# A change to a kernel

A Trainium2 kernel in Tile. Each change is traced through the code before it is run; then its result is given, and at the end why.

## The inputs

From the reference program:

~~~python
D_MODEL = 1024
BATCH = 1
SEQ = 512
DEPTH = 2
DEC_BATCH = 1
DEC_SEQ = 32
PAST_LEN = 256
CHUNK = 64
N_META = 16
N_MIXERS = 2
N_GLA_LAYERS = (DEPTH + 1) // 2
N_MLA_LAYERS = DEPTH // 2
D_FF = 2816
RMS_EPS = 1e-6
GLA_HEADS = 4
GLA_KEY_DIM = D_MODEL // 2
GLA_VALUE_DIM = D_MODEL
GLA_DK = GLA_KEY_DIM // GLA_HEADS
GLA_DV = GLA_VALUE_DIM // GLA_HEADS
GLA_GATE_RANK = 16
GLA_GATE_NORMALIZER = 16.0
GLA_BLOCK = CHUNK
GLA_IN_DIM = 2 * GLA_KEY_DIM + 2 * GLA_VALUE_DIM + GLA_GATE_RANK
MLA_HEADS = 8
MLA_Q_RANK = 384
MLA_KV_RANK = 256
MLA_NOPE = 128
MLA_ROPE = 64
MLA_V = 128
MLA_DOWN_DIM = MLA_Q_RANK + MLA_KV_RANK + MLA_ROPE
ROPE_THETA = 10000.0
Q_BLOCK = 128
kernel_name = "hybrid_gla_mla_macaron_stream_step"
~~~

The reference program's inputs, by name, type and shape:

~~~text
x_prompt: float32 [1, 512, 1024]
x_sample: float32 [1, 32, 1024]
state_gla: float32 [1, 1, 4, 128, 256]
cache_mla_latent: float32 [1, 1, 256, 256]
cache_mla_rope: float32 [1, 1, 256, 64]
meta_tokens: float32 [16, 1024]
ffn1_norm: float32 [2, 1024]
ffn1_w_gate: float32 [2, 1024, 2816]
ffn1_w_up: float32 [2, 1024, 2816]
ffn1_w_down: float32 [2, 2816, 1024]
mix_norm: float32 [2, 1024]
gla_w_in: float32 [1, 1024, 3088]
gla_w_gate_up: float32 [1, 16, 512]
gla_b_gate: float32 [1, 512]
gla_head_norm: float32 [1, 256]
gla_w_out: float32 [1, 1024, 1024]
mla_w_down: float32 [1, 1024, 704]
mla_q_norm: float32 [1, 384]
mla_w_uq: float32 [1, 384, 1536]
mla_kv_norm: float32 [1, 256]
mla_w_uk: float32 [1, 256, 8, 128]
mla_w_uv: float32 [1, 256, 8, 128]
mla_w_out: float32 [1, 1024, 1024]
ffn2_norm: float32 [2, 1024]
ffn2_w_gate: float32 [2, 1024, 2816]
ffn2_w_up: float32 [2, 1024, 2816]
ffn2_w_down: float32 [2, 2816, 1024]
final_norm: float32 [1024]
~~~

## The kernel

This version passes the check below. Parts that the changes do not touch are left out, as marked.

~~~python
from contextlib import ExitStack
from functools import partial
import numpy as np
import concourse.bass as bass
import concourse.tile as tile
from concourse import mybir
from concourse._compat import with_exitstack
F32 = mybir.dt.float32
F32R = mybir.dt.float32r
I32 = mybir.dt.int32
AF = mybir.ActivationFunctionType
ALU = mybir.AluOpType
AX = mybir.AxisListType
PSUM = bass.MemoryType.PSUM
P = 128
D = 1024
ND = D // P
SEQ, LS, META, PAST, CHUNK = 512, 32, 16, 256, 64
T = SEQ + LS + META
TQ = SEQ + LS
KP = META + SEQ
KPAD = KP + 48
KS = PAST + LS
D_FF = 2816
FT = D_FF // P
GROUPS = ((0, 2), (2, 6), (6, 10), (10, 14), (14, 22))
GH, MH = 4, 8
GATE = 16
EPS = 1e-6
HALF_T = ((0, T // 2), (T // 2, T))
HALF_Q = ((0, TQ // 2), (TQ // 2, TQ))
SCALE = (128 + 64) ** -0.5
NEG = -3.0e38
RSQ_MAGIC = float(0x5F3759DF - 2**22 - 2**30)
NORM_COLS = {}
# ... lines 36 to 40 left out
NCOLS = _c
V_COLS = (256 + GATE, 256, 256, 256)
V_PARTS = ((3, 3, 2), (4, 4), (4, 4), (4, 4))
def weight_plan():
    plan = []
    def ffn(i, l):
        for gi, (f0, f1) in enumerate(GROUPS):
            for f in range(f0, f1):
                plan.append((("g", i, l, f), 8))
                plan.append((("u", i, l, f), 8))
            for m in range(ND):
                plan.append((("d", i, l, gi, m), f1 - f0))
# ... lines 53 to 72 left out
    off, where = 0, {}
    for key, nb in plan:
# ... lines 75 to 78 left out
PLAN, WSIZE = weight_plan()
class Normed(list):
    def __init__(self, net, name, halves):
        self.net, self.w0, self.halves, self.y = net, NORM_COLS[name], halves, None
        self.squared, self.scaled = [0, 0], [False, False]
    def parts(self, m, hf):
        net, nc = self.net, self.net.nc
        c = slice(*self.halves[hf])
        if not self:
            self.extend((net.xtile(), net.xtile()) for _ in range(ND))
            self.y = net.np_.tile([P, T], F32, name="yn", tag="yn")
        hm, w = net.h[:, m, c], net.nv[:, self.w0 + m:self.w0 + m + 1]
        hi, lo = self[m]
        nc.scalar.activation(hi[:, c], hm, AF.Copy, scale=w)
        nc.vector.scalar_tensor_tensor(lo[:, c], hm, w, hi[:, c].bitcast(F32), op0=ALU.mult, op1=ALU.subtract)
    def square(self, hf):
        c0, c1 = self.halves[hf]
        m = self.squared[hf]
        self.net.square(self.net.h[:, m, c0:c1], c1 - c0, hf, m == 0)
        self.squared[hf] += 1
    def __call__(self, m, hf):
        self.parts(m, hf)
        self.square(hf)
    def scale(self, hf):
        c = slice(*self.halves[hf])
        if not self.scaled[hf]:
            while self.squared[hf] < ND:
                self.square(hf)
            self.net.nc.scalar.copy(self.y[:, c], self.net.roots(hf, c.stop - c.start, D)())
            self.scaled[hf] = True
        return self.y[:, c]
class Quads(Normed):
    SETS = (("b11", "b21"), ("t5",), ("t6", "b22", "t7", "t4"))
    ORDER = [(m, hf) for i in range(4) for hf in (0, 1) for m in (i, 4 + i)]
    def __init__(self, net, name, halves, pool, tmp):
        super().__init__(net, name, halves)
        self.pool, self.tmp = pool, tmp
        self.count, self.ahead, self.left = 0, 0, []
        self.n = halves[0][1]
        self.sets, self.kept, self.made = None, {}, set()
        self.lazy, self.early, self.finish = False, [], {}
    def place(self, op, i):
        if self.sets is None:
            self.sets = {}
            for ops in self.SETS:
                k = len(ops)
                tiles = [self.pool.tile([P, 2, k, 280], F32R, name="x", tag=f"x{k}", bufs=4) for _ in range(4)]
                for j, o in enumerate(ops):
                    self.sets[o] = j, tiles
            self.y = self.net.np_.tile([P, T], F32, name="yn", tag="yn")
        j, tiles = self.sets[op]
        return tiles[i][:, 0, j, :self.n], tiles[i][:, 1, j, :self.n]
    def operand(self, op):
        if self.lazy and op not in self.made:
            self.make(op)
        return [self.place(op, i) for i in range(4)]
    def weight(self, m):
        return self.net.nv[:, self.w0 + m:self.w0 + m + 1]
    def piece(self, m, hf):
        return self.net.h[:, m, slice(*self.halves[hf])]
    def scaled_parts(self, op, i, m):
        nc = self.net.nc
        hi, lo = self.place(op, i)
        h, w = self.piece(m, 0), self.weight(m)
        nc.scalar.activation(hi, h, AF.Copy, scale=w)
        nc.vector.scalar_tensor_tensor(lo, h, w, hi.bitcast(F32), op0=ALU.mult, op1=ALU.subtract)
    def parts(self, m, hf):
# ... lines 146 to 150 left out
        elif m < 4:
            b12, t5 = (self.tmp.tile([P, 280], F32, name=x, tag=x, bufs=2)[:, :n] for x in ("b12", "t5"))
# ... lines 153 to 156 left out
        else:
            b12, t5 = self.kept.pop(i)
            q = self.tmp.tile([P, 4, 280], F32, name="q", tag="q", bufs=2)
# ... lines 160 to 167 left out
    def square(self, m):
        net, nc = self.net, self.net.nc
        c1 = self.halves[1][1]
        sq = self.tmp.tile([P, T], F32, name="sq2", tag="sq2", bufs=2)
        nc.scalar.activation(sq[:, :c1], net.h[:, m, :c1], AF.Square)
        for hf, (a, b) in enumerate(self.halves):
            if m == 0:
                net.accs[hf] = net.np_.tile([P, 280], F32, name="acc", tag="acc")
                nc.vector.tensor_copy(net.accs[hf][:, :b - a], sq[:, a:b])
            else:
                acc = net.accs[hf][:, :b - a]
                nc.vector.tensor_tensor(acc, acc, sq[:, a:b], op=ALU.add)
    def __call__(self, m, hf):
        self.parts(m, hf)
        if hf == 1:
            self.square(m)
        self.count += 1
        if self.count == self.ahead:
            self.left = [self.net.first_weights(*self.ffn, q) for q in range(2)]
    def make(self, op):
# ... lines 188 to 193 left out
        for i in range(4):
# ... lines 195 to 206 left out
            elif op == "t4":
                v.scalar_tensor_tensor(t6, self.piece(4 + i, 0), self.weight(4 + i), t6, op0=ALU.mult, op1=ALU.add)
                net.split(*self.place("t4", i), t6)
            elif op == "b22":
                net.split(*self.place("b22", i), b22)
        self.made.add(op)
    def roots(self, hf):
        c0, c1 = self.halves[hf]
        if self.lazy:
            for m in range(ND):
                Normed.square(self, hf)
        self.finish[hf] = self.net.roots(hf, c1 - c0, D)
    def scale(self, hf):
        c0, c1 = self.halves[hf]
        if not self.scaled[hf]:
            self.net.nc.scalar.copy(self.y[:, c0:c1], self.finish[hf]())
            self.scaled[hf] = True
        return self.y[:, c0:c1]
class Pools:
    def __init__(self, tc, side):
        self.tc, self.side, self.es = tc, side, ExitStack()
    def __call__(self, name, bufs=1):
        return self.es.enter_context(self.tc.tile_pool(name=name, bufs=bufs, side=self.side, reuse_waits="tile"))
    def close(self):
        self.es.close()
class Net:
    def __init__(self, ctx, tc, a):
        self.tc, self.nc, self.a, self.ctx = tc, tc.nc, a, ctx
        E = lambda **k: ctx.enter_context(tc.tile_pool(**k))
        self.g = E(name="g", bufs=1)
        self.w = E(name="w", bufs=4)
        self.xp = None
        self.np_ = E(name="np", bufs=2)
        self.banks, self.ps = None, None
        nc = self.nc
        self.h = self.g.tile([P, ND, T], F32, name="h")
        self.nv = self.g.tile([P, NCOLS], F32, name="nv")
        self.ident = self.g.tile([P, P], F32, name="ident")
        self.ones = self.g.tile([P, P], F32, name="ones")
# ... lines 246 to 248 left out
    def psum(self, ffn):
        if self.banks:
            self.banks.close()
        else:
            self.ctx.callback(lambda: self.banks.close())
        self.banks = ExitStack()
        self.ps = self.banks.enter_context(self.tc.tile_pool(name="psf" if ffn else "psm", bufs=1, space=PSUM,
                                                             reuse_waits="tile"))
        self.bufs = dict(Y=2) if ffn else dict(ps=3, s=5)
    def bank(self, tag="ps"):
        if tag not in self.bufs:
            tag = "Y"
        return self.ps.tile([P, 512], F32, name=tag, tag=tag, bufs=self.bufs[tag])
    def bank2(self, tag):
        return self.ps.tile([P, 2, 512], F32, name=tag, tag=tag)
    def xtile(self):
        return self.xp.tile([P, T], F32R, name="x", tag="x")
    def split(self, hi, lo, src):
        self.nc.scalar.copy(hi, src)
        self.nc.vector.tensor_tensor(lo, src, hi.bitcast(F32), op=ALU.subtract)
    def load(self, key, pieces=1):
        if key in self.early:
            return self.early.pop(key)
        off, n = PLAN[key]
        raw = self.w.tile([P, 8 * P], F32, name="raw", tag="raw", bufs=2)
        hi = self.w.tile([P, 8, P], F32R, name="whi", tag="whi")
        lo = self.w.tile([P, 8, P], F32R, name="wlo", tag="wlo")
        self.nc.sync.dma_start(raw[:, :n], self.a["W"][off:off + P * n].rearrange("(p c) -> p c", p=P))
        hf, lf = (t.rearrange("p a b -> p (a b)") for t in (hi, lo))
        s = n // pieces
        for j in range(0, n, s):
            self.split(hf[:, j:j + s], lf[:, j:j + s], raw[:, j:j + s])
        return hi, lo
    def first_weights(self, i, l, q):
        raw = self.w.tile([P, 8 * P], F32, name="raw", tag="raw", bufs=2)
        self.quadrant(raw, i, l, 0, q)
        return self.whole(raw)
    def quadrant(self, t, i, l, f, q):
        for j, x in enumerate("gu"):
            off, n = PLAN[x, i, l, f + q // 2]
            src = self.a["W"][off:off + P * n].rearrange("(p k c) -> p k c", p=P, k=2)[:, q % 2]
            self.nc.sync.dma_start(t[:, 512 * j:512 * j + 512], src)
    def whole(self, src):
        hi = self.w.tile([P, 8, P], F32R, name="whi", tag="whi")
        lo = self.w.tile([P, 8, P], F32R, name="wlo", tag="wlo")
        self.split(*(t.rearrange("p a b -> p (a b)") for t in (hi, lo)), src)
        return hi, lo
    def prefetch(self, *keys):
        for key in keys:
            self.early[key] = self.load(key)
    def mm(self, out, w, b0, xs, cols, more=False):
        hi, lo = w
        c = slice(*cols)
        n = len(xs)
        f = partial(self.nc.tensor.matmul, out, skip_group_check=more)
        for k, (xh, xl) in enumerate(xs):
            f(hi[:, b0 + k, :], xh[:, c], start=not more and k == 0, stop=False)
            f(lo[:, b0 + k, :], xh[:, c], start=False, stop=False)
        for k, (xh, xl) in enumerate(xs):
            f(hi[:, b0 + k, :], xl[:, c], start=False, stop=k == n - 1)
    def mm3(self, out, a, b, first, last):
        pe = self.nc.tensor
        pe.matmul(out, a[0], b[0], start=first, stop=False)
        pe.matmul(out, a[1], b[0], start=False, stop=False)
        pe.matmul(out, a[0], b[1], start=False, stop=last)
    def square(self, src, n, half, first):
        nc = self.nc
        if first:
            acc = self.np_.tile([P, 280], F32, name="acc", tag="acc")
            self.accs[half] = acc
            nc.scalar.activation(acc[:, :n], src, AF.Square)
        else:
            acc = self.accs[half]
            sq = self.np_.tile([P, 280], F32, name="sq", tag="sq")
            nc.scalar.activation(sq[:, :n], src, AF.Square)
            nc.vector.tensor_tensor(acc[:, :n], acc[:, :n], sq[:, :n], op=ALU.add)
    def roots(self, half, n, dim):
# ... lines 326 to 328 left out
        first = (0, P, n - P)
        for j, c in enumerate(first):
            pe.matmul(s[:, j:j + 1], acc[:, c:c + P], self.ones[:, :1], start=True, stop=True)
        y, vh, t = (self.np_.tile([P, 3], F32, name=x, tag=x) for x in ("ry", "rv", "rt"))
        self.rsqrt(y, s[:, :3], vh, t, dim)
        def finish():
            out = self.bank("s")
            for j in (2, 0, 1):
                pe.transpose(out[:, first[j]:first[j] + P], y[:, j:j + 1].to_broadcast([P, P]), self.ident)
            return out[:, :n]
        return finish
    def rsqrt(self, y, s, vh, t, dim):
        v, act = self.nc.vector, self.nc.scalar
        v.tensor_scalar(vh, s, -0.5 / dim, -0.5 * EPS, op0=ALU.mult, op1=ALU.add)
        v.tensor_scalar(y.bitcast(I32), vh.bitcast(I32), -0.5, RSQ_MAGIC, op0=ALU.mult, op1=ALU.add)
        for _ in range(3):
            if y.shape[-1] > 3:
                act.activation(t, y, AF.Square)
            else:
                v.tensor_tensor(t, y, y, op=ALU.mult)
            v.tensor_tensor(t, t, vh, op=ALU.mult)
            v.scalar_tensor_tensor(y, t, 1.5, y, op0=ALU.add, op1=ALU.mult)
    def quads(self, i, l, f, raws, early, left):
        nc = self.nc
        def load(q):
            t = raws.tile([P, 8 * P], F32, name="fr", tag="fr")
            self.quadrant(t, i, l, f, q)
            return t
        r11 = load(0)
        if early:
            early.pop(0)()
        r12 = load(1)
        if early:
            early.pop(0)()
        add = lambda out, x, y: nc.vector.tensor_tensor(out, x, y, op=ALU.add)
        yield left.pop(0) if left else self.whole(r11)
        yield left.pop(0) if left else self.whole(r12)
        r21, r22 = load(2), load(3)
        s1 = raws.tile([P, 8 * P], F32, name="fr", tag="fr")
        add(s1, r21, r22)
        add(r21, r21, r11)
        add(r11, r11, s1)
        yield self.whole(r11)
        yield self.whole(s1)
        yield self.whole(r21)
        yield self.whole(r22)
        add(r12, r12, r11)
        yield self.whole(r12)
    def gate_up(self, i, l, f, xs, act, raws, tp, between):
# ... lines 378 to 382 left out
        def product(to, op, more=False):
            if xs.lazy and op in ("b11", "b21"):
                w, x = next(left), xs.operand(op)
            else:
                x, w = xs.operand(op), next(left)
            for j in range(2):
                self.mm(to[:, j, :n], w, 4 * j, x, (0, n), more)
        def gap():
            done.append(0)
            between(len(done))
        def copy(of, tag):
            r = tp.tile([P, 2, 280], F32, name="r", tag=tag, bufs=1)
            nc.scalar.copy(r[:, :, :n], of[:, :, :n])
            return r
        def finish(j, hf, bank, r, how):
            gu = tp.tile([P, 2, 280], F32, name="gu", tag="gu", bufs=2)
# ... lines 399 to 411 left out
        A = self.bank2("A")
# ... lines 413 to 415 left out
        C = self.bank2("C")
# ... lines 417 to 427 left out
        B = self.bank2("B")
# ... lines 429 to 438 left out
        D = self.bank2("C")
# ... lines 440 to 445 left out
    def down(self, i, l, gi, acts, halves, order, after=None):
        nc = self.nc
        L = {}
        def piece(m, hf):
            if m not in L:
                L[m] = self.load(("d", i, l, gi, m))
            c0, c1 = halves[hf]
            n, c = c1 - c0, slice(c0, c1)
            Y = self.bank()
            self.mm(Y[:, :n], L[m], 0, acts, halves[hf])
            nc.vector.scalar_tensor_tensor(self.h[:, m, c], Y[:, :n], 0.5, self.h[:, m, c], op0=ALU.mult, op1=ALU.add)
            if after is not None:
                after(m, hf)
        return [partial(piece, m, hf) for m, hf in order]
    def ffn(self, i, l, xs, halves, side, turn):
        ap, fw = Pools(self.tc, side), Pools(self.tc, side)
        acp = ap(f"act{i}{l}")
        if xs.lazy:
            free = [acp.tile([P, 2, T // 2], F32, name="xt", tag=f"a{x}{j}") for j in range(4, 8) for x in "hl"]
            xs.tmp = [t[:, k, :] for t in free for k in range(2)]
        raws, tp = fw(f"raw{i}{l}", 6), fw(f"tmp{i}{l}", 1)
        fill = []
        last = len(GROUPS) - 1
        for gi, (f0, f1) in enumerate(GROUPS):
            j0 = 4 * (gi % 2) if gi < last else 0
            acts = [(acp.tile([P, T], F32R, name=f"ah{j}", tag=f"ah{j}"),
                     acp.tile([P, T], F32R, name=f"al{j}", tag=f"al{j}")) for j in range(j0, j0 + 4 if gi == last else j0 + f1 - f0)]
            slots = [7 * min((f1 - f0) // 2, 2) - 1]
            def between(k):
                if slots[0] <= 0 or (slots[0] == 7 * min((f1 - f0) // 2, 2) - 1 and k < 2):
                    return
                for _ in range(-(-len(fill) // slots[0])):
                    fill.pop(0)()
                slots[0] -= 1
            for f in range(f0, f1, 2):
                if gi == last and f == f0 + 4:
                    assert not fill
                    acts += [(acp.tile([P, T], F32R, name=f"ah{j}", tag=f"ah{j}"),
                              acp.tile([P, T], F32R, name=f"al{j}", tag=f"al{j}")) for j in range(4, 8)]
                self.gate_up(i, l, f, xs, acts[f - f0:f - f0 + 2], raws, tp, between)
            assert not fill
            order = [(m, hf) for m in range(ND) for hf in (0, 1)]
            if gi < last:
                fill = self.down(i, l, gi, acts, halves, order)
        fw.close()
        after = turn()
        order = Quads.ORDER if isinstance(after, Quads) else (
            [(0, 0), (1, 0), (0, 1), (1, 1), (2, 0), (3, 0), (2, 1), (3, 1)] + [(m, hf) for hf in (0, 1) for m in range(4, 8)])
        for f in self.down(i, l, last, acts, halves, order, after):
            f()
        ap.close()
    def gla_constants(self, one):
        nc, a = self.nc, self.a
        mask = one.tile([P, T], F32, name="rmask")
        causal = one.tile([P, P], mybir.dt.uint32, name="causal")
        causs = one.tile([48, 48], mybir.dt.uint32, name="causs")
        wgu = one.tile([GATE, 512], F32, name="wgu")
        for t, name in ((wgu, "wgu"), (mask, "rmask"), (causal, "causal"), (causs, "causs")):
            nc.sync.dma_start(t, a[name])
        aTs = [one.tile([P, P], F32, name=f"aT{j}") for j in range(3)]
        aTq = [one.tile([48, 48], F32, name=f"aTq{j}") for j in range(2)]
        for t in aTs + aTq:
            nc.gpsimd.memset(t, 0.0)
        facs = [one.tile([P, 16], F32, name=f"fac{j}") for j in range(2)]
        for t in facs:
            nc.gpsimd.memset(t, 1.0)
        onec = one.tile([P, 1], F32, name="onec")
        nc.gpsimd.memset(onec, 1.0)
        return mask, causal, causs, wgu, aTs, aTq, facs, onec
    def gla(self, xs, begin, side):
        nc, tc, a = self.nc, self.tc, self.a
        nv = self.nv
        kept, gone = Pools(tc, side), Pools(tc, side)
        op = kept("glo", 8)
        mask, causal, causs, wgu, aTs, aTq, facs, onec = self.gla_constants(gone("gl1"))
        bg, hn = NORM_COLS["bg"], NORM_COLS["hn"]
        if True:
            one = gone("gl1b")
            two = gone("gl2", 2)
            gd = one.tile([GATE, T], F32, name="gd")
            yt = one.tile([P, 5], F32, name="yt")
            xt = one.tile([P, ND, 112], F32R, name="xt")
            gap = one.tile([P, ND, 16], F32, name="gap")
            nc.gpsimd.memset(gap, 0.0)
            nc.gpsimd.tensor_copy(xt[:, :, 48:64], gap)
            for k, (xh, xl) in enumerate(xs):
                nc.gpsimd.tensor_copy(xt[:, k, :48], xh[:, SEQ:].bitcast(F32))
                nc.gpsimd.tensor_copy(xt[:, k, 64:], xl[:, SEQ:].bitcast(F32))
            npair = 0
            outs = [None] * GH
            def wout(g):
                order = [(m, hf) for m in range(ND) for hf in (0, 1)]
                if g == 1:
                    gone.close()
                    after = begin()
                    order = Quads.ORDER
                L = {}
                for m, hf in order:
                    if m // 2 not in L:
                        L[m // 2] = self.load(("go", g, m // 2))
                    c0, c1 = HALF_T[hf]
                    Y = self.bank()
                    self.mm(Y[:, :c1 - c0], L[m // 2], 4 * (m % 2), outs[2 * g] + outs[2 * g + 1], (c0, c1))
                    nc.vector.tensor_tensor(self.h[:, m, c0:c1], Y[:, :c1 - c0], self.h[:, m, c0:c1], op=ALU.add)
                    if g == 1:
                        after(m, hf)
            def values(h):
                nv_ = V_COLS[h]
                wv = [self.load(("v", h, j)) for j in range(len(V_PARTS[h]))]
                if h == 0:
                    xs.scale(0)
                    xs.scale(1)
                ks = []
                for w, nk in zip(wv, V_PARTS[h]):
                    wh, wl = (t.rearrange("p a b -> p (a b)") for t in w)
                    ks.extend((wh[:, k * nv_:(k + 1) * nv_], wl[:, k * nv_:(k + 1) * nv_]) for k in range(nk))
                v = two.tile([P, 5, 256], F32, name="v")
                for i in (0, 1, 4, 2, 3) if h == 0 else (4, 0, 1, 2, 3):
                    c0 = i * P
                    c1 = min(c0 + P, T)
                    m = c1 - c0
                    V = self.bank()
                    y = yt[:m, i:i + 1]
                    if i < 4:
                        out = V[:, :nv_]
                        for (xh, xl), (wh, wl) in zip(xs, ks):
                            nc.tensor.matmul(out, xh[:, c0:c1], wh, start=wh is ks[0][0], stop=False)
                            nc.tensor.matmul(out, xl[:, c0:c1], wh, start=False, stop=False)
                        for (xh, xl), (wh, wl) in zip(xs, ks):
                            nc.tensor.matmul(out, xh[:, c0:c1], wl, start=False, stop=wl is ks[-1][1])
                    else:
                        out = V[:112, :nv_]
                        for j in range(2):
                            for k, w in enumerate(ks):
                                nc.tensor.matmul(out, xt[:, k, :], w[j], start=j == k == 0, stop=j == 1 and k == ND - 1)
                    if h == 0:
                        tr = self.bank("s")
                        nc.tensor.transpose(tr[:m, :P], xs.y[:, c0:c1], self.ident)
                        nc.scalar.copy(y, tr[:m, 0:1])
                        gt = two.tile([P, GATE], F32, name="gt")
                    pieces = [(v[:m, i, :], slice(0, 256))]
                    if h == 0:
                        pieces.append((gt[:m], slice(256, nv_)))
                    for dst, c in pieces:
                        if i < 4:
                            nc.scalar.activation(dst, V[:m, c], AF.Copy, scale=y)
                        else:
                            nc.scalar.activation(dst, V[64:112, c], AF.Copy, scale=y)
                            nc.vector.scalar_tensor_tensor(dst, V[:m, c], y, dst, op0=ALU.mult, op1=ALU.add)
                    if h == 0:
                        tr = self.bank("s")
                        nc.tensor.transpose(tr[:GATE, :m], gt[:m], self.ident[:m, :m])
                        nc.scalar.copy(gd[:, c0:c1], tr[:GATE, :m])
                return v
            def queries_keys(h):
                qg = two.tile([P, T], F32, name="qg")
                kg = two.tile([P, T], F32, name="kg")
                wq = self.load(("q", h))
                wk = self.load(("k", h))
                for w, dst, s in ((wq, qg, 128 ** -0.5), (wk, kg, 1.0)):
                    for c0, c1 in HALF_T:
                        Q = self.bank()
                        self.mm(Q[:, :c1 - c0], w, 0, xs, (c0, c1))
                        nc.vector.scalar_tensor_tensor(dst[:, c0:c1], Q[:, :c1 - c0], s, xs.y[:, c0:c1],
                                                       op0=ALU.mult, op1=ALU.mult)
                return qg, kg
            def gates(h):
                ab = one.tile([P, T], F32, name="ab")
                mn = one.tile([P, T], F32, name="mn")
                b = nv[:, bg + h:bg + h + 1]
                for c0, c1 in HALF_T:
                    Z = self.bank()
# ... lines 618 to 626 left out
                E1 = two.tile([P, T], F32, name="E1")
                E2 = mn
                E3 = one.tile([P, T], F32, name="E3")
# ... lines 630 to 642 left out
                elab = two.tile([P, 4, 1], F32, name="elab")
# ... lines 644 to 646 left out
            for h in range(GH):
                state = two.tile([P, 256], F32, name="state")
# ... lines 649 to 657 left out
                kd = two.tile([P, T], F32, name="kd")
# ... lines 659 to 663 left out
                qS = one.tile([P, T], F32, name="qS")
                nc.gpsimd.tensor_copy(qS[:, SEQ:TQ], qg[:, SEQ:TQ])
                nc.gpsimd.memset(qS[:, TQ:], 0.0)
                kS = one.tile([P, SEQ], F32, name="kS")
# ... lines 668 to 672 left out
                kts = one.tile([48, P], F32, name="kts")
# ... lines 674 to 676 left out
                kt = two.tile([P, 4, P], F32, name="kt")
# ... lines 678 to 682 left out
                ss = two.tile([P, 16], F32, name="ss")
                def head_norm(i, O, m):
                    junk = one.tile([P, 256], F32, name="junk")
                    nc.scalar.activation(junk[:m], O[:m, :256], AF.Square, accum_out=ss[:m, i:i + 1])
                    y = two.tile([P, 1], F32, name="yo", bufs=4)
                    t1 = two.tile([P, 1], F32, name="t1")
                    t2 = two.tile([P, 1], F32, name="t2")
                    self.rsqrt(y[:m], ss[:m, i:i + 1], t1[:m], t2[:m], 256)
                    o = two.tile([P, 256], F32, name="on", bufs=5)
                    nc.scalar.activation(o[:m], O[:m, :256], AF.Copy, scale=y[:m])
                    on.append(o)
                at = aTq[h % 2]
                A = self.bank("s")
                nc.tensor.matmul(A[:48, :48], kg[:, SEQ:T], qg[:, SEQ:T], start=True, stop=True)
                nc.vector.copy_predicated(at, causs, A[:48, :48])
                O = self.bank("s")
# ... lines 699 to 701 left out
                U = self.bank("s")
                nc.tensor.matmul(U[:, :256], kts[LS:48, :], v[LS:48, 4, :], start=True, stop=True)
                S = two.tile([P, 256], F32, name="S", bufs=3)
                nc.scalar.copy(S, U[:, :256])
                U = self.bank("s")
                nc.tensor.matmul(U[:, :256], kts[:LS, :], v[:LS, 4, :], start=True, stop=True)
                Sn = one.tile([P, 256], F32, name="Sn")
                nc.vector.scalar_tensor_tensor(Sn, state, E1[:, TQ - 1:TQ], U[:, :256], op0=ALU.mult, op1=ALU.add)
                nc.scalar.dma_start(a["o_ss"][h], Sn)
                for p in range(4):
                    c0 = p * P
                    A = self.bank("s")
# ... lines 714 to 720 left out
                    O = self.bank("s")
# ... lines 722 to 724 left out
                    U = self.bank("s")
                    nc.tensor.matmul(U[:, :256], kt[:, p, :], v[:, p, :], start=True, stop=True)
                    S2 = two.tile([P, 256], F32, name="S", bufs=3)
                    nc.vector.scalar_tensor_tensor(S2, S, elab[:, p, :], U[:, :256], op0=ALU.mult, op1=ALU.add)
                    S = S2
                nc.scalar.dma_start(a["o_sp"][h], S)
                wr = [self.load(("r", m)) for m in (2 * h, 2 * h + 1)]
                r = [two.tile([P, T], F32, name="r") for _ in range(2)]
                ot = [(op.tile([P, T], F32R, name="o", tag="o"), op.tile([P, T], F32R, name="o", tag="o")) for _ in range(2)]
                def project(j, hf):
                    c0, c1 = HALF_T[hf]
                    R = self.bank()
                    self.mm(R[:, :c1 - c0], wr[j], 0, xs, (c0, c1))
                    nc.vector.tensor_tensor(r[j][:, c0:c1], R[:, :c1 - c0], xs.y[:, c0:c1], op=ALU.mult)
                    nc.scalar.activation(r[j][:, c0:c1], r[j][:, c0:c1], AF.Silu)
                def turn(j, i0, i1):
                    tr = self.bank("s")
                    for i in range(i0, i1):
                        m = 48 if i == 0 else P
                        nc.tensor.transpose(tr[:, (i - i0) * P:(i - i0) * P + m], on[i][:m, j * P:(j + 1) * P],
                                            self.ident[:m, :m])
                    return tr
                def gate(j, tr, c0, c1):
                    n = c1 - c0
                    of = two.tile([P, 280], F32, name="of")
                    nc.vector.scalar_tensor_tensor(of[:, :n], tr, nv[:, hn + j:hn + j + 1], r[j][:, c0:c1],
                                                   op0=ALU.mult, op1=ALU.mult)
                    self.split(ot[j][0][:, c0:c1], ot[j][1][:, c0:c1], of[:, :n])
# ... lines 753 to 756 left out
                if h < GH - 1:
                    project(1, 1)
                    if h == 2:
                        wout(0)
                tr = [turn(j, 1, 5) for j in range(2)]
                for j in range(2):
                    gate(j, tr[j][:, :c], 0, c)
# ... lines 764 to 766 left out
                    gate(j, tr[j][:, c:], c, SEQ)
                    gate(j, turn(j, 0, 1)[:, :T - SEQ], SEQ, T)
                outs[h] = ot
            wout(1)
        kept.close()
    def temp(self, tag):
        return self.np_.tile([P, 280], F32, name=tag, tag=tag, bufs=1 if tag in ("vh", "t", "y") else 2)
    def rope(self, sw, u, dst, src, n, cols):
        nc = self.nc
        c = slice(*cols)
        for i in range(4):
            j = i ^ 1
            nc.scalar.copy(sw[32 * i:32 * i + 32, :n], src[32 * j:32 * j + 32, :n])
        nc.vector.tensor_tensor(u[:, :n], src[:, :n], self.cos[:, c], op=ALU.mult)
        nc.gpsimd.tensor_tensor(sw[:, :n], sw[:, :n], self.sin[:, c], op=ALU.mult)
        nc.vector.tensor_tensor(dst, u[:, :n], sw[:, :n], op=ALU.add)
    def softmax(self, pool, p, parts):
        nc = self.nc
        st = pool.tile([P, 8], F32, name="st", tag="st", bufs=4)
        for i, (s, n, c) in enumerate(parts):
            nc.vector.reduce_max(st[:, i:i + 1], s[:, :n], axis=AX.X)
        if len(parts) == 2:
            nc.vector.tensor_tensor(st[:, 0:1], st[:, 0:1], st[:, 1:2], op=ALU.max)
        nc.vector.tensor_scalar(st[:, 2:3], st[:, 0:1], -SCALE, None, op0=ALU.mult)
        for i, (s, n, c) in enumerate(parts):
            nc.scalar.activation(p[:, c:c + n], s[:, :n], AF.Exp, bias=st[:, 2:3], scale=SCALE,
                                 accum_out=st[:, 3 + i:4 + i])
# ... lines 794 to 796 left out
        n = sum(q[1] for q in parts)
        nc.vector.tensor_scalar(p[:, :n], p[:, :n], st[:, 5:6], None, op0=ALU.mult)
    def mla_constants(self, one, side):
        nc, a = self.nc, self.a
        r1 = lambda sh, name: one.tile(sh, F32R, name=name)
# ... lines 802 to 807 left out
        self.cos = one.tile([P, T], F32, name="cos")
        self.sin = one.tile([P, T], F32, name="sin")
        nc.scalar.dma_start(self.cos, a["cos"])
        nc.scalar.dma_start(self.sin, a["sin"])
        with self.tc.tile_pool(name="mlc", bufs=1, side=side, reuse_waits="tile") as tp:
            latT = tp.tile([P, 2, PAST], F32, name="latT")
            lat = tp.tile([P, 2, 256], F32, name="lat")
            rpT = tp.tile([P, PAST], F32, name="rpT")
            zero = tp.tile([P, 2, 48], F32, name="zero")
            nc.scalar.dma_start(latT, a["latT"])
            nc.scalar.dma_start(lat, a["lat"])
            nc.scalar.dma_start(rpT, a["rpT"])
            nc.gpsimd.memset(zero, 0.0)
            for t in kp:
                nc.vector.tensor_copy(t[:, :, KP:], zero)
# ... lines 823 to 826 left out
    def mla(self, xs, turn, side):
        nc, tc, a = self.nc, self.tc, self.a
        nv = self.nv
        gone, brief = Pools(tc, side), Pools(tc, side)
        one = gone("ml1")
        kp, rp, ks, rs, kt, cq = self.mla_constants(one, side)
        (kph, kpl), (rph, rpl), (ksh, ksl), (rsh, rsl), (kth, ktl), (cqh, cql) = kp, rp, ks, rs, kt, cq
        if True:
            two = gone("ml2", 2)
            kp = brief("mlk")
            if True:
                ck = kp.tile([P, 2, T], F32, name="ck")
                cn = kp.tile([P, 2, T], F32, name="cn")
                krf = kp.tile([P, T], F32, name="krf")
                cq = kp.tile([P, 3, TQ], F32, name="cq")
# ... lines 842 to 845 left out
                L = [self.load(("wd", 0)), self.load(("wd", 1))]
                norms = {}
                def latent_norm(hf):
                    c0, c1 = HALF_T[hf]
                    y = norms.pop(hf)()
                    for m in range(2):
                        w0 = NORM_COLS["kvn"] + m
                        nc.vector.scalar_tensor_tensor(cn[:, m, c0:c1], ck[:, m, c0:c1], nv[:, w0:w0 + 1], y,
                                                       op0=ALU.mult, op1=ALU.mult)
                    for s0, s1, hi, lo, d in segs[hf]:
                        self.split(hi[:, :, d:d + s1 - s0], lo[:, :, d:d + s1 - s0], cn[:, :, s0:s1])
                xs.scale(0)
                for hf, (c0, c1) in enumerate(HALF_T):
                    n = c1 - c0
                    for m in range(2):
                        Y = self.bank(("s", "ps")[hf])
# ... lines 862 to 868 left out
                for hf, (c0, c1) in enumerate(HALF_T):
                    n = c1 - c0
                    Y = self.bank()
# ... lines 872 to 877 left out
                    sw, u = (kp.tile([P, 280], F32, name=x, tag=x, bufs=2) for x in ("sw", "ru"))
# ... lines 879 to 884 left out
                yq = self.np_.tile([P, T], F32, name="yn", tag="yn")
                def query_roots(hf):
                    norms[hf] = self.roots(hf, HALF_Q[hf][1] - HALF_Q[hf][0], 384)
                def query_norm(hf):
                    c = slice(*HALF_Q[hf])
                    nc.scalar.copy(yq[:, c], norms.pop(hf)())
                    for t in (self.cos, self.sin):
                        nc.gpsimd.tensor_tensor(t[:, c], t[:, c], yq[:, c], op=ALU.mult)
                L = [self.load(("wd", 3 + m)) for m in range(2)]
                for hf, (c0, c1) in enumerate(HALF_Q):
                    n = c1 - c0
                    for m in range(3):
                        if m == 2 and len(L) == 2:
                            L.append(self.load(("wd", 5)))
                        Y = self.bank()
# ... lines 900 to 915 left out
    def attention(self, gone, two, cqs, yq, query_norm, kph, kpl, rph, rpl, ksh, ksl, rsh, rsl, kth, ktl, turn):
        nc, tc, a = self.nc, self.tc, self.a
        pe = nc.tensor
        at = gone("at")
        after = []
        pw = (256, 384, 512, 576)
        pt = [at.tile([P, w], F32, name=f"p{t}") for t, w in enumerate(pw)]
# ... lines 923 to 925 left out
        def queries(pr):
            ha, hb = 2 * pr, 2 * pr + 1
            W = {}
            def rotary(c0, c1):
# ... lines 930 to 936 left out
                Y = self.bank()
# ... lines 938 to 945 left out
            def plain(j, h, c0, c1):
                n = c1 - c0
                c = slice(c0, c1)
                Y = self.bank()
                self.mm(Y[:, :n], W["n"], 3 * j, cqs, (c0, c1))
                qf = self.temp(("vh", "t")[j])
                nc.vector.tensor_tensor(qf[:, :n], Y[:, :n], yq[:, c], op=ALU.mult)
                self.split(q[h][0][:, c], q[h][1][:, c], qf[:, :n])
            return [f for c in HALF_Q for f in (partial(rotary, *c), partial(plain, 0, ha, *c), partial(plain, 1, hb, *c))]
        oS = {}
        def sample(g):
            flat = lambda t: t.rearrange("p a b -> p (a b)")
            V = {}
            def latent():
                w = self.load(("ukT", g))
                V["r"] = at.tile([P, P], F32R, name="qrs")
                qs = V["s"] = [at.tile([P, 3, P], F32R, name=x)[:, 0, :] for x in ("pth", "ptl")]
# ... lines 963 to 973 left out
            def latent2():
                w, qs = V["w"], V["s"]
                V["x"] = x = at.tile([P, KS], F32, name="psm")
                for i in range(2):
                    ql = self.bank("s")
                    b = slice(4 * i, 4 * i + 4)
                    self.mm3(ql, qs, (flat(w[0][:, b, :]), flat(w[1][:, b, :])), True, True)
                    for j in range(2):
                        d = slice((2 * i + j) * LS, (2 * i + j + 1) * LS)
                        nc.scalar.copy(x[d, :256], ql[d, j * 256:(j + 1) * 256])
            def latent3():
                ql = self.bank("s")
                for r in range(2):
                    pe.transpose(ql[:, r * P:(r + 1) * P], V["x"][:, r * P:(r + 1) * P], self.ident)
                V["q"] = at.tile([P, 2, P], F32R, name="qlh"), at.tile([P, 2, P], F32R, name="qll")
                self.split(flat(V["q"][0]), flat(V["q"][1]), ql[:, :256])
            def weights():
                qlh, qll = V["q"]
                s = self.bank("s")
                for r in range(2):
                    self.mm3(s[:, :KS], (qlh[:, r, :], qll[:, r, :]), (ksh[:, r, :], ksl[:, r, :]), r == 0, False)
                pe.matmul(s[:, :KS], V["r"], rsh, start=False, stop=False)
                pe.matmul(s[:, :KS], V["r"][:64, :], rsl[:64, :], start=False, stop=True)
                V["p"] = at.tile([P, KS], F32, name="psm")
                self.softmax(at, V["p"], [(s, KS, 0)])
            def turn():
                p = V["p"]
                tr = self.bank("s")
                for j in range(3):
                    n = min(P, KS - j * P)
                    pe.transpose(tr[:n, j * P:(j + 1) * P], p[:, j * P:j * P + n], self.ident)
                pth, ptl = V["t"] = at.tile([P, 3, P], F32R, name="pth"), at.tile([P, 3, P], F32R, name="ptl")
                self.split(flat(pth[:, :2, :]), flat(ptl[:, :2, :]), tr[:, :256])
                self.split(pth[:LS, 2, :], ptl[:LS, 2, :], tr[:LS, 256:384])
            def mix():
                pth, ptl = V["t"]
                ol = self.bank("s")
                for r in range(2):
                    for j in range(3):
                        n = min(P, KS - j * P)
                        rc = slice(r * P, (r + 1) * P)
                        self.mm3(ol[:, rc], (kth[:n, j, rc], ktl[:n, j, rc]), (pth[:n, j, :], ptl[:n, j, :]), j == 0, j == 2)
                V["o"] = at.tile([P, 2, P], F32R, name="qlh"), at.tile([P, 2, P], F32R, name="qll")
                self.split(flat(V["o"][0]), flat(V["o"][1]), ol[:, :256])
            def out():
                w = self.load(("uv", g))
                V["y"] = x = at.tile([P, KS], F32, name="psm")
                o = self.bank("s")
                for r in range(2):
                    b = slice(4 * r, 4 * r + 4)
                    self.mm3(o, (V["o"][0][:, r, :], V["o"][1][:, r, :]), (flat(w[0][:, b, :]), flat(w[1][:, b, :])),
                             r == 0, r == 1)
                for j in range(4):
                    d = slice(j * LS, (j + 1) * LS)
                    nc.scalar.copy(x[d, :P], o[d, j * P:(j + 1) * P])
            def out2():
                o = self.bank("s")
                pe.transpose(o[:, :P], V["y"][:, :P], self.ident)
                oS[g] = at.tile([P, P], F32, name="oS")
                nc.scalar.copy(oS[g], o[:, :P])
            return [latent, latent2, latent3, weights, turn, mix, out, out2]
        kt, vt = {}, {}
        def keys(h):
            def half(c0, c1):
                if c0 == 0:
                    kt[h] = two.tile([P, KP], F32R, name="kh", tag="kh"), two.tile([P, KP], F32R, name="kl", tag="kl")
                    W.append(self.load(("uk", h)))
                kh, kl = kt[h]
                Y = self.bank()
                self.mm(Y[:, :c1 - c0], W[0], 0, [(kph[:, r, :], kpl[:, r, :]) for r in range(2)], (c0, c1))
                self.split(kh[:, c0:c1], kl[:, c0:c1], Y[:, :c1 - c0])
            W = []
            return [partial(half, 0, KP // 2), partial(half, KP // 2, KP)]
        def values(pr):
            def piece(i):
                if i == 0:
                    vt[pr] = at.tile([P, 5, 256], F32R, name="vh"), at.tile([P, 5, 256], F32R, name="vl")
                    W.append(self.load(("uvp", pr)))
                vh, vl = vt[pr]
                n = P if i < 4 else 64
                c = slice(i * P, i * P + n)
                Y = self.bank()
                for r in range(2):
                    w = tuple(t[:, 2 * r:2 * r + 2, :].rearrange("p a b -> p (a b)") for t in W[0])
                    self.mm3(Y[:n, :256], (kph[:, r, c], kpl[:, r, c]), w, r == 0, r == 1)
                self.split(vh[:n, i, :], vl[:n, i, :], Y[:n, :256])
            W = []
            return [partial(piece, i) for i in range(5)]
# ... lines 1062 to 1080 left out
        def transposes(h, t):
            if t == 0:
                pT[h] = (at.tile([P, 4, 512], F32R, name="pTh"), at.tile([P, 4, 512], F32R, name="pTl"),
                         at.tile([64, P], F32R, name="eh"), at.tile([64, P], F32R, name="el"))
# ... lines 1085 to 1096 left out
        def weigh(h):
# ... lines 1098 to 1100 left out
            O = self.bank()
# ... lines 1102 to 1111 left out
        def wout(heads):
            nk = len(heads)
            per = 8 // nk
            W = {}
            def piece(m, hf):
                if not W:
                    for h in heads:
                        j = h % 4
                        self.split(outs[h][0][:, SEQ:TQ], outs[h][1][:, SEQ:TQ], oS[h // 4][:, j * LS:(j + 1) * LS])
                    if heads[-1] == MH - 1:
                        gone.close()
                        after.append(turn())
                if m // per not in W:
                    W[m // per] = self.load(("mo", heads[0], m // per))
                c0, c1 = HALF_Q[hf]
                Y = self.bank()
                self.mm(Y[:, :c1 - c0], W[m // per], nk * (m % per), [outs[h] for h in heads], (c0, c1))
                nc.vector.tensor_tensor(self.h[:, m, c0:c1], Y[:, :c1 - c0], self.h[:, m, c0:c1], op=ALU.add)
                if heads[-1] == MH - 1:
                    after[0](m, hf)
            if heads[-1] == MH - 1:
                return [partial(piece, m, hf) for m, hf in Quads.ORDER]
            return [partial(piece, m, hf) for m in range(ND) for hf in (0, 1)]
        def weave(main, fill):
            n = len(main)
            for i, f in enumerate(main):
                f()
                for g in fill[len(fill) * i // n:len(fill) * (i + 1) // n]:
                    g()
        v0 = values(0)
        for f in keys(0) + query_norm[:1] + keys(1) + query_norm[1:] + v0[:2] + queries(0):
            f()
        weave([partial(scores, 0, t) for t in range(4)], v0[2:] + queries(1))
        wo = wout((0, 1)), wout((2, 3))
        sa, sb = sample(0), sample(1)
        q2 = queries(2)
        def spread(xs, ys):
            n = len(ys)
            return [f for i in range(n) for f in xs[len(xs) * i // n:len(xs) * (i + 1) // n] + [ys[i]]]
# ... lines 1151 to 1154 left out
        for h in range(MH):
            main = []
            for t in range(4):
                main.append(partial(transposes, h, t))
                if h < MH - 1:
                    main.append(partial(scores, h + 1, t))
            weave(main, fill[h])
            weigh(h)
        for f in wout((4, 5, 6, 7)):
            f()
@with_exitstack
def tile_stream_step(ctx: ExitStack, tc: tile.TileContext, a: dict):
    nc = tc.nc
    net = Net(ctx, tc, a)
    nc.sync.dma_start(net.nv, a["nv"])
    def quads(name, halves, side):
        x, t = Pools(tc, side), Pools(tc, side)
        xs = Quads(net, name, halves, x("xf"), None if name == "f1_0" else t("xt"))
        xs.pools = x, t
        return xs
    x0 = quads("f1_0", HALF_T, "left")
    def x_in(k0, k1, hf):
        c0, c1 = HALF_T[hf]
        nc.sync.dma_start(net.h[:, k0:k1, c0:c1], a["xT"][:, k0:k1, c0:c1])
    x0.lazy = True
    x0.early = [lambda: x_in(4, 8, 0), lambda: (x_in(0, 4, 1), x_in(4, 8, 1), nc.sync.dma_start(net.ident, a["ident"]))]
    x_in(0, 2, 0)
    x_in(2, 4, 0)
    def to_mixer(xs, name, side, n):
        def turn():
            xs.pools[0].close()
            pools = Pools(tc, side)
            net.xp = pools("xm", n)
            mixed.append((Normed(net, name, HALF_T), pools))
            return mixed[-1][0]
        return turn
    def to_quads(xs, name, halves, side, ffn):
        def turn():
            if xs is not None:
                xs.pools[0].close()
            mixed.append(quads(name, halves, side))
            mixed[-1].ffn, mixed[-1].ahead = ffn, 8 if xs is None else 12
            return mixed[-1]
        return turn
    mixed = []
    net.psum(True)
    net.ffn(1, 0, x0, HALF_T, "right", to_mixer(x0, "mix_0", "left", 16))
    ys, pools = mixed[-1]
    net.psum(False)
    net.gla(ys, to_quads(None, "f2_0", HALF_T, "right", (2, 0)), "left")
    pools.close()
    xs = mixed[-1]
    xs.pools[1].close()
    net.psum(True)
    net.ffn(2, 0, xs, HALF_T, "left", to_quads(xs, "f1_1", HALF_T, "right", (1, 1)))
    xs = mixed[-1]
    xs.pools[1].close()
    net.ffn(1, 1, xs, HALF_T, "left", to_mixer(xs, "mix_1", "right", 20))
    ys, pools = mixed[-1]
    net.psum(False)
    net.mla(ys, to_quads(None, "f2_1", HALF_Q, "left", (2, 1)), "left")
    pools.close()
    xs = mixed[-1]
    xs.pools[1].close()
    net.psum(True)
    w0 = NORM_COLS["final"]
    pending = []
    def normed(hf, finish):
        c0, c1 = HALF_Q[hf]
        y = []
        def piece(k):
            if not y:
                y.append(finish())
            nc.vector.scalar_tensor_tensor(net.h[:, k, c0:c1], net.h[:, k, c0:c1], net.nv[:, w0 + k:w0 + k + 1],
                                           y[0], op0=ALU.mult, op1=ALU.mult)
            (nc.sync, nc.scalar)[k % 2].dma_start(a["o_y"][:, k, c0:c1], net.h[:, k, c0:c1])
        return [partial(piece, k) for k in range(ND)]
    def final(m, hf):
        c0, c1 = HALF_Q[hf]
        n = c1 - c0
        net.square(net.h[:, m, c0:c1], n, hf, m == 0)
        for _ in range(min(3, len(pending))):
            pending.pop(0)()
        if m == ND - 1:
            pending.extend(normed(hf, net.roots(hf, n, D)))
    def to_end():
        xs.pools[0].close()
        return final
    net.ffn(2, 1, xs, HALF_Q, "right", to_end)
    for f in pending:
        f()
def _blocks(w, nk):
    return w.reshape(nk, P, -1).transpose(1, 0, 2)
def _pack(i):
# ... lines 1249 to 1251 left out
    uk, uv, mo = i["mla_w_uk"][0], i["mla_w_uv"][0], i["mla_w_out"][0]
    for key, (off, n) in PLAN.items():
        t = key[0]
        if t in ("g", "u"):
            w = i[f"ffn{key[1]}_w_{'gate' if t == 'g' else 'up'}"][key[2]]
            b = _blocks(w[:, key[3] * P:(key[3] + 1) * P], 8)
        elif t == "d":
            f0, f1 = GROUPS[key[3]]
            m = key[4]
            b = _blocks(i[f"ffn{key[1]}_w_down"][key[2]][f0 * P:f1 * P, m * P:(m + 1) * P], f1 - f0)
        elif t in ("q", "k", "r"):
            c = {"q": 0, "k": 512, "r": 2048}[t] + key[1] * P
            b = _blocks(w_in[:, c:c + P], 8)
        elif t == "v":
            h, j = key[1:]
            w = w_in[:, 1024 + 256 * h:1280 + 256 * h]
            if h == 0:
# ... lines 1269 to 1302 left out
def _cols(v):
    return np.asarray(v).reshape(-1, P).T
def _constants():
# ... lines 1306 to 1318 left out
    cos = np.tile(np.cos(ang), (4, 1)).astype(np.float32)
    sin = np.concatenate([-np.sin(ang), np.sin(ang)] * 2).astype(np.float32)
    return dict(ident=ident, rmask=rmask, causal=causal, causs=causs, cos=cos, sin=sin)
_OUTS = {"o_y": (P, ND, TQ), "o_sp": (GH, P, 256), "o_ss": (GH, P, 256), "o_lat": (P, 2, T), "o_rope": (64, T)}
# ... lines 1323 to 1336 left out
def results(r):
    y = r["o_y"].transpose(1, 0, 2).reshape(D, TQ).T
    lat = r["o_lat"].transpose(1, 0, 2).reshape(256, T).T
    rp = r["o_rope"].T
    prompt = lambda z: np.concatenate([z[TQ:], z[:SEQ]], 0)[None, None]
    f = np.ascontiguousarray
    return (f(y[None, :SEQ]), f(y[None, SEQ:]), f(r["o_sp"][None, None]), f(r["o_ss"][None, None]),
            f(prompt(lat)), f(prompt(rp)), f(lat[None, None, SEQ:TQ]), f(rp[None, None, SEQ:TQ]))
def kernel(**inputs):
    import concourse.bacc as _bacc
    from concourse.bass_utils import run_bass_kernel_spmd as _run
    nc = _bacc.Bacc("TRN2", target_bir_lowering=False, num_devices=1)
    arrays = arrange(inputs)
    aps = {k: nc.dram_tensor(k, v.shape, mybir.dt.from_np(v.dtype), kind="ExternalInput").ap() for k, v in arrays.items()}
    for k, s in _OUTS.items():
        aps[k] = nc.dram_tensor(k, s, F32, kind="ExternalOutput").ap()
    with tile.TileContext(nc) as tc:
        tile_stream_step(tc, aps)
    r = _run(nc, [arrays], core_ids=[0])
    return results({k: np.asarray(r.results[0][k]) for k in _OUTS})
~~~

## The check

Each version is built for the chip and then run in the instruction-level simulator with its race detector on. The run must end, and the outputs must be finite and agree with the reference within bounds. A version can fail by a data race, a semaphore race, a deadlock, NaN or inf, wrong values, a read of memory that it has not written, or a refusal by the build. The simulator fills memory that was never written with NaN and refuses most reads of bytes that still belong to an earlier tile. Tile gives a tile its slot at its first write; tiles of one tag take their slots in the order in which the code first writes them, while other ready work may be reordered; a deadlock over slots is found when the kernel is built.

## Change 1, to the kernel above

~~~diff
--- before.py
+++ after.py
@@ -533,22 +533,18 @@
                 nc.gpsimd.tensor_copy(xt[:, k, 64:], xl[:, SEQ:].bitcast(F32))
             npair = 0
             outs = [None] * GH
-            def wout(g):
-                order = [(m, hf) for m in range(ND) for hf in (0, 1)]
-                if g == 1:
-                    gone.close()
-                    after = begin()
-                    order = Quads.ORDER
+            def wout(g, order, after=None):
                 L = {}
-                for m, hf in order:
+                def piece(m, hf):
                     if m // 2 not in L:
                         L[m // 2] = self.load(("go", g, m // 2))
                     c0, c1 = HALF_T[hf]
                     Y = self.bank()
                     self.mm(Y[:, :c1 - c0], L[m // 2], 4 * (m % 2), outs[2 * g] + outs[2 * g + 1], (c0, c1))
                     nc.vector.tensor_tensor(self.h[:, m, c0:c1], Y[:, :c1 - c0], self.h[:, m, c0:c1], op=ALU.add)
-                    if g == 1:
+                    if after is not None:
                         after(m, hf)
+                return [partial(piece, m, hf) for m, hf in order]
             def values(h):
                 nv_ = V_COLS[h]
                 wv = [self.load(("v", h, j)) for j in range(len(V_PARTS[h]))]
@@ -757,7 +753,8 @@
                 if h < GH - 1:
                     project(1, 1)
                     if h == 2:
-                        wout(0)
+                        for f in wout(0, [(m, hf) for m in range(4) for hf in (0, 1)]):
+                            f()
                 tr = [turn(j, 1, 5) for j in range(2)]
                 for j in range(2):
                     gate(j, tr[j][:, :c], 0, c)
@@ -767,7 +764,12 @@
                     gate(j, tr[j][:, c:], c, SEQ)
                     gate(j, turn(j, 0, 1)[:, :T - SEQ], SEQ, T)
                 outs[h] = ot
-            wout(1)
+            gone.close()
+            rest = wout(0, [(m, hf) for m in range(4, 8) for hf in (0, 1)])
+            for n, f in enumerate(wout(1, Quads.ORDER, begin())):
+                if n % 2 == 0:
+                    rest[n // 2]()
+                f()
         kept.close()
     def temp(self, tag):
         return self.np_.tile([P, 280], F32, name=tag, tag=tag, bufs=1 if tag in ("vh", "t", "y") else 2)
@@ -1193,7 +1195,7 @@
             if xs is not None:
                 xs.pools[0].close()
             mixed.append(quads(name, halves, side))
-            mixed[-1].ffn, mixed[-1].ahead = ffn, 8 if xs is None else 12
+            mixed[-1].ffn, mixed[-1].ahead = ffn, 0 if ffn == (2, 0) else 8 if xs is None else 12
             return mixed[-1]
         return turn
     mixed = []
~~~

### Trace

1. The hunks, in the diff's order.
 - Hunk 1: `wout(g)` becomes `wout(g, order, after=None)`, which returns a list of `partial(piece, m, hf)`. It touches weight tags `raw`/`whi`/`wlo`, PSUM tag `ps`, `self.h`, and tiles `outs[2g]`, `outs[2g+1]` (tag `o` of pool `glo`).
 - Hunk 2: at `h == 2` only m = 0..3 of group 0 run (8 pieces).
 - Hunk 3: after the head loop come `gone.close()`, `rest` = group 0 with m = 4..7, then group 1 over `Quads.ORDER` with `begin()`, one `rest` piece before every even n. Same tags, read later.
 - Hunk 4: `ahead` becomes 0 for `ffn == (2, 0)`. It touches `left` and the weight tags through `first_weights`.

2. Hunk 1, the refactor. `L` belongs to each `wout` call and `piece` closes over it, so group 0's two calls have separate dictionaries. The first call loads `("go", 0, 0)` and `("go", 0, 1)`; the second loads `("go", 0, 2)` and `("go", 0, 3)`. No key is loaded twice within group 0. The operands `hi[:, b0 + k, :]` with b0 = 4 * (m % 2) and k = 0..3 stay inside the 8 blocks. `partial` is imported at the top of the file. This part closes.

3. Hunk 3, index and order of the interleave. Question: does `after(m, hf)` run before group 0 has been added into that piece of `h`? `Quads.ORDER` starts (0,0), (4,0), (0,1), (4,1), (1,0), (5,0). `rest` is (4,0), (4,1), (5,0), (5,1) and so on.
 - n = 0 runs rest[0] = (4,0), then group 1's (0,0). n = 1 runs (4,0).
 - n = 2 runs rest[1] = (4,1), then (0,1). n = 3 runs (4,1).
 - n = 8 runs rest[4] = (6,0), then (2,0). n = 9 runs (6,0).
 - n = 14 runs rest[7] = (7,1), then (3,1). n = 15 runs (7,1).

 Every m ≥ 4 piece receives group 0 directly before its group 1 piece, and m < 4 received it at h = 2. All 16 + 16 pieces are covered, so the sums into `h` are complete and `after` sees both.

4. Weight slots in the tail. `whi` and `wlo` have 4 slots each. First writes run: rest 2, group-1 0, group-1 2, rest 3 (at n = 8, m = 6), group-1 1, group-1 3. The fifth needs rest 2's slot, last read by rest[3] at n = 6. The sixth needs group-1 0's slot, last read by (1,1) at n = 6. Both reads precede the new loads in code order, so no cycle arises within the tail by itself.

5. Hunk 4. `__call__` does `self.count += 1` and then `if self.count == self.ahead`. Counts run from 1 to 16 and never equal 0, so `left` stays `[]`. In `quads`, `yield left.pop(0) if left else self.whole(r11)` then splits the raw quadrant. `r11` and `r12` are loaded by `load(0)` and `load(1)` in any case, so the first weights come from written bytes. The call site in `gate_up` is left out, but the printed generator handles an empty list.

6. Life of the tiles that `rest` reads. Question: do `outs[0]` and `outs[1]` still hold their slots after the loop? The pool is `op = kept("glo", 8)`, so tag `o` has 8 slots. Each head makes
 `ot = [(op.tile(..., tag="o"), op.tile(..., tag="o")) for _ in range(2)]`, four tiles. Head 0 takes slots 0–3 and head 1 takes 4–7. Head 2 needs four more, and head 3 four after that, and these must all be head 0's and head 1's. Sixteen tiles share eight slots.

7. In the earlier text, `wout(0)` at h = 2 ran all 16 pieces before head 2's first `gate`, whose `self.split(ot[j][0]..., ot[j][1]...)` is the first write of head 2's tiles. All reads of `outs[0]` and `outs[1]` were therefore ahead of the write that needs their slots. After the change, m = 4..7 reads
 `outs[2 * g] + outs[2 * g + 1]` with g = 0 only in the tail. A tile's release depends on all its accessors, so head 0's four slots are freed only after rest[7]'s matmuls.

8. Question: could the scheduler run `rest` early and so free the slots? `rest` needs `h`, weight slots and `ps` banks, and none of its data comes from head 2's `ot`. The slots have to be followed.
 - Head 2's `split` into `ot` waits for rest[7].
 - `of` is `two.tile([P, 280], ..., name="of")` with 2 slots. Each `of` is released by its split, so the third `gate` of head 2 cannot write its `of`, and the later gates stop.
 - Those gates read `r[j][:, c0:c1]`. Tag `r` in `two` has 2 slots, both held by head 2. Head 3's `r` tiles wait for their release.
 - Head 3's `project` writes `r[j]` from `R = self.bank()`, tag `ps` with 3 banks. A bank filled by head 3's projection is not drained while `r` has no slot. Each head projects two j in two halves, so head 3 has four `R` tiles (some calls are in unprinted lines; the printed `project(1, 1)` is for h < 3).
 - `rest`'s `Y = self.bank()` is the same tag `ps` and is first written after all of head 3's. With every half needing projection, four undrained `R` tiles face three banks, so `Y` never gets its turn.

9. That last link uses calls partly unprinted, so a second route is checked. Head 3's `wr` tiles are released only once its projection matmuls have run. With the fourth projection lacking a bank, its `wr` stays held. Any further weight turn adds to the blockage but is not needed for it.
 Even apart from the banks, rest[0] is written after `begin()`, and `gone.close()` precedes it. Between rest pieces stand group 1's pieces, which read head 2's and head 3's `ot`. rest[4] loads `("go", 0, 3)`, the fourth weight of the tail, and rest[7] comes after fourteen group-1 pieces.

10. Closing the cycle on printed lines alone: before rest[7], fourteen group-1 pieces (n = 0..13) each take a `Y` of tag `ps`, and three such banks exist. Each of those pieces needs its half of `outs[2]` through `outs[2 * g] + outs[2 * g + 1]` with g = 1. `outs[2]` cannot be written until head 0's or head 1's tiles are released, which needs rest[7]. rest[7]'s `Y` comes after those pieces' `Y` tiles in tag order, and they cannot be drained. So rest[7] waits for group 1, group 1 waits for head 2's `ot`, and that waits for rest[7]. No ordering of ready work breaks this.

11. Weighing. The sums, indices and the `ahead` change close. The slot cycle over tag `o` is certain on every schedule. It is not a stale read, because the slot is not handed over while a reader remains. The forecast is that the build finds a deadlock over slots: head 2's `ot` tiles wait for reads of `outs[0]` that lie behind work needing head 2's `ot`.

Verdict before the run: it deadlocks (chance of passing: 3 in 100).

### Result

The version deadlocked.

~~~text
DeadlockException: Deadlock detected!
Tile o_6549 (needed by I-6797, InstTensorCopy from kernel.py::267) is waiting for a slot of tag 'o' (without tag= or offset=, a tile's tag is its name) of pool 'glo' (bufs=8); all of that tag's slots are held by o_5299, o_5300, o_5301, o_5302, o_5924, o_5925, o_5926, o_5927.
Tile of_6803 (needed by I-6804, InstTensorScalarPtr from kernel.py::746) is waiting for a slot of tag 'of' (without tag= or offset=, a tile's tag is its name) of pool 'gl2' (bufs=2); all of that tag's slots are held by of_6795, of_6799.
Tile r_7296 (needed by I-7327, InstTensorTensor from kernel.py::734) is waiting for a slot of tag 'r' (without tag= or offset=, a tile's tag is its name) of pool 'gl2' (bufs=2); all of that tag's slots are held by r_6547, r_6548.
Tile ps_7401 (needed by I-7402, InstMatmult from kernel.py::305) is waiting for a slot of tag 'ps' (without tag= or offset=, a tile's tag is its name) of pool 'psm' (bufs=3); all of that tag's slots are held by ps_7302, ps_7329, ps_7356.
Tile whi_7709 (needed by I-7712, InstTensorCopy from kernel.py::267) is waiting for a slot of tag 'whi' (without tag= or offset=, a tile's tag is its name) of pool 'w' (bufs=4); all of that tag's slots are held by whi_7125, whi_7458, whi_7478, whi_7513.
Tile raw_7750 (needed by I-7753, InstDMACopy from kernel.py::276) is waiting for a slot of tag 'raw' (without tag= or offset=, a tile's tag is its name) of pool 'w' (bufs=2); all of that tag's slots are held by raw_7708, raw_7728.
Tile s_7388 (needed by I-7389, InstMatmult from kernel.py::740) is waiting for a slot of tag 's' (without tag= or offset=, a tile's tag is its name) of pool 'psm' (bufs=5); all of that tag's slots are held by s_6785, s_6790, s_6807, s_6817, s_7383.
If the tiles on a line above must be live at the same time, raise bufs= for their tag or give some of them another tag.
  line 1355, in kernel: with tile.TileContext(nc) as tc:
~~~

## Trying a fix

Step 10 found this cycle: `o_6549`, head 2's first `ot` tile, waits for one of the eight `o` slots held by `o_5299` to `o_5302` (head 0) and `o_5924` to `o_5927` (head 1), all read by `rest` behind group 1's pieces.

~~~diff
--- before.py
+++ after.py
@@ -534,5 +534,5 @@
             npair = 0
             outs = [None] * GH
-            def wout(g, order, after=None):
+            def wout(g, order, after=None, k0=0, k1=4):
                 L = {}
                 def piece(m, hf):
@@ -541,5 +541,5 @@
                     c0, c1 = HALF_T[hf]
                     Y = self.bank()
-                    self.mm(Y[:, :c1 - c0], L[m // 2], 4 * (m % 2), outs[2 * g] + outs[2 * g + 1], (c0, c1))
+                    self.mm(Y[:, :c1 - c0], L[m // 2], 4 * (m % 2) + k0, (outs[2 * g] + outs[2 * g + 1])[k0:k1], (c0, c1))
                     nc.vector.tensor_tensor(self.h[:, m, c0:c1], Y[:, :c1 - c0], self.h[:, m, c0:c1], op=ALU.add)
                     if after is not None:
@@ -727,5 +727,6 @@
                 wr = [self.load(("r", m)) for m in (2 * h, 2 * h + 1)]
                 r = [two.tile([P, T], F32, name="r") for _ in range(2)]
-                ot = [(op.tile([P, T], F32R, name="o", tag="o"), op.tile([P, T], F32R, name="o", tag="o")) for _ in range(2)]
+                ot = [tuple(self.xtile() if h == GH - 1 else op.tile([P, T], F32R, name="o", tag="o") for _ in range(2))
+                      for _ in range(2)]
                 def project(j, hf):
                     c0, c1 = HALF_T[hf]
@@ -754,5 +755,6 @@
                     project(1, 1)
                     if h == 2:
-                        for f in wout(0, [(m, hf) for m in range(4) for hf in (0, 1)]):
+                        for f in (wout(0, [(m, hf) for m in range(4) for hf in (0, 1)])
+                                  + wout(0, [(m, hf) for m in range(4, 8) for hf in (0, 1)], k1=2)):
                             f()
                 tr = [turn(j, 1, 5) for j in range(2)]
@@ -766,5 +768,5 @@
                 outs[h] = ot
             gone.close()
-            rest = wout(0, [(m, hf) for m in range(4, 8) for hf in (0, 1)])
+            rest = wout(0, [(m, hf) for m in range(4, 8) for hf in (0, 1)], k0=2)
             for n, f in enumerate(wout(1, Quads.ORDER, begin())):
                 if n % 2 == 0:
~~~

Head 0's products finish at `h == 2`, so head 2 takes its four slots. Head 1 stays for `rest`, and head 3 takes four of the 16 `x` slots once its projections have read `xs`. No pool grows. The main risk is a head 3 projection in the left-out lines placed behind more gates than the two `of` slots allow; likely only the first two gates precede it. Chance of passing: 85 in 100.

The patched version passed the check.

The pass confirms that no slot cycle remains and that the sums agree; the patched version was not run on a chip. It cures the fault, at a price: head 0's products for m = 4..7 go back to `h == 2`, `("go", 0, 2)` and `("go", 0, 3)` load twice, and `h` takes eight more additions. "Behind group 1's pieces" is false of `rest[0]`, which precedes them all. The forecast's projection risk rested on left-out lines.

## Why change 1 failed

The rule: a tile needs a free slot at its first write, as the check's text says, and a held slot comes free only after the last use of its tile, since a release depends on all of the tile's accessors. Before the change, all sixteen group-0 pieces ran at `h == 2`, ahead of head 2's first `gate`. Nothing that head 2's `ot` waited for could then stand behind work that needed that `ot`.

On a chip. The build stops while the instructions are being ordered, so no program exists and nothing reaches a chip.

The trace in hindsight. The trace's forecast of a deadlock was right. Steps 6, 7 and 10 decided it on printed lines.

Step 3 is false in "receives group 0 directly before its group 1 piece": `rest[0]` = (4,0) is followed by group 1's (0,0), and only then by group 1's (4,0). The order of the sums still holds.

Steps 8 and 9 rested on left-out calls for four `R` tiles. The build's message agrees with them, with all three `ps` banks held, and with step 8's stop at head 2's third `gate`.

The deadlock left the interleaved sums of step 3 and the `ahead` change of step 5 unrun. The patched version keeps both and passed, though group 0 now reaches m = 4..7 in two parts, and neither was tested alone.

To carry over. When a change moves the last reads of a rotating tag's tiles later, count the tiles first written in between against the tag's slots, and check that the moved reads do not stand behind work that needs those later tiles.
